# A change to a kernel

A Trainium2 kernel in raw Bass. Each change is traced through the code before it is run; then its result is given, and at the end why.

## The inputs

From the reference program:

~~~python
D_MODEL = 1024
BATCH = 1
SEQ = 1024
DEPTH = 2
GRID_W = 64
CTX_LEN = 256
N_EVEN = (DEPTH + 1) // 2
N_ODD = DEPTH // 2
RET_HEADS = 4
RET_DK = 128
RET_DV = 128
RET_CHUNK = 128
CONV_CH = D_MODEL // 2
CONV_WIDTH = 31
MLA_HEADS = 8
MLA_Q_LORA = D_MODEL // 2
MLA_KV_LORA = D_MODEL // 4
MLA_NOPE = 128
MLA_ROPE = 64
MLA_V = 128
MLA_QK = MLA_NOPE + MLA_ROPE
ATTN_BLOCK = 128
N_EXPERTS = 16
EC_CAPACITY_FACTOR = 2
EXPERT_FF = 1024
ROPE_BASE = 10000.0
EPS = 1e-6
A_QK = RET_HEADS * RET_DK
A_V = RET_HEADS * RET_DV
EVEN_SPLIT = (A_QK, 2 * A_QK, 2 * A_QK + A_V, 2 * A_QK + 2 * A_V, 2 * A_QK + 3 * A_V, 2 * A_QK + 3 * A_V + CONV_CH)
EVEN_IN = 2 * A_QK + 3 * A_V + 2 * CONV_CH
EVEN_MIX = A_V + CONV_CH
ODD_SPLIT = (MLA_Q_LORA, MLA_Q_LORA + MLA_KV_LORA)
ODD_IN = MLA_Q_LORA + MLA_KV_LORA + MLA_ROPE
ODD_MIX = MLA_HEADS * MLA_V
kernel_name = "hybrid_retention_conv_mla_ecmoe_dit"
~~~

The reference program's inputs, by name, type and shape:

~~~text
x: float32 [1, 1024, 1024]
c: float32 [1, 1024]
ctx: float32 [1, 256, 1024]
c_ctx: float32 [1024]
mod_w: float32 [2, 1024, 6144]
mod_b: float32 [2, 6144]
norm1_g: float32 [2, 1024]
norm2_g: float32 [2, 1024]
ev_w_in: float32 [1, 1024, 3584]
ret_decay_f: float32 [1, 4]
ret_decay_b: float32 [1, 4]
ret_gn_g: float32 [1, 512]
conv_w: float32 [1, 31, 512]
conv_b: float32 [1, 512]
conv_ln_g: float32 [1, 512]
conv_ln_b: float32 [1, 512]
ev_w_out: float32 [1, 1024, 1024]
od_w_in: float32 [1, 1024, 832]
mla_q_a_g: float32 [1, 512]
mla_kv_a_g: float32 [1, 256]
mla_w_uq: float32 [1, 512, 1536]
mla_w_ukv: float32 [1, 256, 2048]
mla_qk_g_q: float32 [1, 192]
mla_qk_g_k: float32 [1, 192]
od_w_out: float32 [1, 1024, 1024]
router_w: float32 [2, 1024, 16]
moe_w_gate: float32 [2, 16, 1024, 1024]
moe_w_up: float32 [2, 16, 1024, 1024]
moe_w_down: float32 [2, 16, 1024, 1024]
~~~

## The kernel

This version passes the check below. Parts that the changes do not touch are left out, as marked.

~~~python
from contextlib import ExitStack
import concourse.bass as bass
from concourse import mybir
F32 = mybir.dt.float32
F32R = mybir.dt.float32r
U32 = mybir.dt.uint32
ALU = mybir.AluOpType
ACT = mybir.ActivationFunctionType
AX = mybir.AxisListType
P = 128
D = 1024
KD = D // P
SEQ = 1024
CTX = 256
XT = SEQ // P
CT = CTX // P
NT = XT + CT
TOK = SEQ + CTX
HALF = D // 2
BANK = 512
# ... lines 21 to 33 left out
EVC = 7
# ... lines 35 to 37 left out
NOPE = 128
ROPE = 64
QKD = NOPE + ROPE
# ... lines 41 to 43 left out
NE = 16
FF = 1024
FB = FF // P
CAPX = 2 * SEQ // NE
CAPC = 2 * CTX // NE
PW = KD * 256
PIECE = KD * 512
PIECES = 6
HALVES = 2 * PIECES
RING = 4
# ... lines 54 to 59 stand in the diff
    def __call__(self, name):
        s = self.nc.alloc_semaphore(self.stage + "_" + name)
        self.held.append(s)
        return s
    def pair(self, name):
        return [self(name + "0"), self(name + "1")]
    def release(self):
        self.nc.clear_and_free_semaphores(self.held)
        self.nc.all_engine_barrier()
def tiles_of(nc, st, stage):
    def tile(name, shape, dt=F32):
        return st.enter_context(nc.sbuf_tensor(stage + "_" + name, shape, dt))
    return tile
class Carve:
    def __init__(self, ring, at):
        self.ring, self.at = ring, at
    def __call__(self, width):
        piece = self.ring[:, self.at:self.at + width]
        self.at += width
        assert self.at <= EVC * 2 * PW
        return piece
def rows(dram, t, n=P):
# ... lines 82 to 84 left out
def mod_row(mod_d, stream, layer, which):
    a = layer * NMOD + which * D
    return mod_d[stream, a:a + D].partition_broadcast(P)
class At:
    def __init__(self, i, b):
        self.i, self.b, self.t = i, b, 2 * i + b
    def plus(self, n):
        return At(self.i + (self.b + n) // 2, (self.b + n) % 2)
    def exists(self, n):
        return not isinstance(self.i, int) or 0 <= self.t < n
    def stream(self):
        return int(isinstance(self.i, int) and self.t >= XT)
def run(eng, step, pairs, lo, hi):
    for i in range(lo):
        step(At(i, 0))
        step(At(i, 1))
    if hi > lo:
        with eng.Fori(lo, hi) as i:
            step(At(i, 0))
            step(At(i, 1))
    for i in range(max(lo, hi), pairs):
        step(At(i, 0))
        step(At(i, 1))
def transpose_tile(nc, g, bank, src, blocks=range(KD)):
    for n, k in enumerate(blocks):
        last = nc.tensor.transpose(g.psum[:, bank + n // 4, (n % 4) * P:(n % 4 + 1) * P],
                                   src[:, k * P:(k + 1) * P], g.ident[:, :])
# ... lines 112 to 117 left out
def per_head(col, width, n=HEADS):
    return col.unsqueeze(2).to_broadcast([P, n, width])
def rope_steps(nc, pool, signal, base, out, src, cs, tmp, parts, seg):
# ... lines 121 to 132 left out
    nc.gpsimd.tensor_tensor(out, out, tmp, ALU.add).then_inc(signal, 1)
# ... lines 134 to 158 left out
def front(nc, io, g, conv):
    with ExitStack() as st:
        tile = tiles_of(nc, st, "fr")
        sem = Signals(nc, "fr")
# ... lines 163 to 179 left out
        arow, brow = ([yf[:, (2 * m + n) * D:(2 * m + n + 1) * D] for m in range(2)] for n in range(2))
# ... lines 181 to 185 left out
        ssq, ms, rstd = ([tile(f"{n}{b}", [P, 1]) for b in range(2)] for n in ("ssq", "ms", "rstd"))
        g0_in = [sem(f"g0_in{k}") for k in range(KD)]
        raw_in, x_in, cs_in = sem.pair("raw_in"), sem.pair("x_in"), sem.pair("cs_in")
# ... lines 189 to 194 left out
        squared, rstd_set, scaled, h_set = sem("squared"), sem("rstd_set"), sem("scaled"), sem("h_set")
        h_turned, hh_set, hl_set = sem("h_turned"), sem("hh_set"), sem("hl_set")
# ... lines 197 to 210 left out
        def before(steps, s):
# ... lines 212 to 215 left out
        with nc.Block() as block:
            @block.sync
            def _(sp):
                def load_x(t):
                    if t >= 2:
                        sp.wait_ge(scaled, t)
                    sp.dma_start(x[t % 2], rows(io["tok"], t)).then_inc(x_in[t % 2], 16)
# ... lines 223 to 487 left out
            def _(dve):
# ... lines 489 to 591 left out
                done = 0
# ... lines 593 to 614 left out
def retention(nc, io, g, conv):
    with ExitStack() as st:
        tile = tiles_of(nc, st, "re")
        sem = Signals(nc, "re")
        dirs = range(2)
        TREC = 4 * HALF
# ... lines 621 to 624 left out
        carve = Carve(g.ring, NT * TREC)
# ... lines 626 to 646 left out
        scored, masked, qx_set, kz_set, kv_sum, out_sum, state_set, stat, root, shift, normed, gated, added = (
# ... lines 648 to 659 left out
        with nc.Block() as block:
# ... lines 661 to 761 left out
            def _(dve):
# ... lines 763 to 799 left out
                def moments(i, d):
                    dve.wait_ge(out_sum[d], i + 1)
                    if i:
                        dve.wait_ge(root[d], 2 * i - 1)
# ... lines 804 to 809 left out
                def shifted(i, d):
                    dve.wait_ge(root[d], 2 * i + 2)
# ... lines 812 to 847 left out
            def _(pool):
# ... lines 849 to 855 left out
                def gated_output(i, d):
# ... lines 857 to 866 left out
                    nc.gpsimd.tensor_tensor(total[t], total[t], xh[d][:, :], ALU.add).then_inc(added[d], 1)
                def roots(i, d):
                    pool.wait_ge(stat[d], 2 * HEADS * (i + 1))
                    if i:
                        pool.wait_ge(root[d], 2 * i)
                    nc.gpsimd.tensor_scalar(ve[d][:, :], mv[d][:, :, 1], EPS, None, ALU.add).then_inc(root[d], 1)
                    pool.wait_ge(root[d], 2 * i + 1)
                    if i:
                        pool.wait_ge(normed[d], i)
                    nc.gpsimd.tensor_tensor(rs[d][:, :], ve[d][:, :], g.mhalf[:, 0:HEADS], ALU.pow).then_inc(root[d], 1)
# ... lines 877 to 879 left out
                for i in range(NT):
# ... lines 881 to 885 left out
                    nc.gpsimd.tensor_scalar(cve[:, :], cmv[:, 1:2], EPS, None, ALU.add).then_inc(c_root, 1)
# ... lines 887 to 900 left out
            def _(act):
# ... lines 902 to 922 left out
                def normalise(i, d):
# ... lines 924 to 928 left out
                    for h in range(HEADS):
                        c = slice(h * P, (h + 1) * P)
# ... lines 931 to 934 left out
                for i in range(NT):
# ... lines 936 to 947 left out
                    for j in range(4):
                        c = slice(j * P, (j + 1) * P)
# ... lines 950 to 952 left out
                    normalise(i, 0)
                normalise(NT - 1, 1)
        sem.release()
def mixer_out(nc, io, g, layer):
    even = layer == 0
    nt = NT if even else XT
    streams = 2 if even else 1
    src = io["tok"] if even else io["x1_d"]
    res = io["x1_d"] if even else io["out"]
# ... lines 962 to 968 stand in the diff
        x = [carve(D) for b in range(2)]
        h = [carve(D) for b in range(2)]
        y = carve(D)
        hT = carve(D)
        ret = [carve(HALF) for b in range(2)]
        w_high, w_low = tile("w_high", [P, WOUT], F32R), tile("w_low", [P, WOUT], F32R)
        mix_high, mix_low = ([tile(f"{n}{b}", [P, D], F32R) for b in range(2)] for n in ("mix_high", "mix_low"))
        ssq, ms, rstd, nmax, esum, rsm = (tile(n, [P, 1]) for n in ("ssq", "ms", "rstd", "nmax", "esum", "rsm"))
        ex, aff = tile("ex", [P, NE]), tile("aff", [P, NE])
        gain_in, a_made = sem("gain_in"), sem("a_made")
        x_in, mix_in, r_in = sem.pair("x_in"), sem.pair("mix_in"), sem.pair("r_in")
        x_out, h_out = sem.pair("x_out"), sem.pair("h_out")
        r_turned = sem("r_turned")
        mix_set = sem("mix_set")
        wh_set, wl_set = sem("wh_set"), sem("wl_set")
        high_set = sem("high_set")
        split = sem("split")
        summed = sem("summed")
        y_set, x_set = sem("y_set"), sem("x_set")
        squared, root = sem("squared"), sem("root")
        scaled, h_set = sem("scaled"), sem("h_set")
        h_turned = sem("h_turned")
        hT_set, routed = sem("hT_set"), sem("routed")
        max_set, exp_set, inv_set, aff_set = sem("max_set"), sem("exp_set"), sem("inv_set"), sem("aff_set")
        aff_turned, affT_set = sem("aff_turned"), sem("affT_set")
        wh, wl = (w[:, :].rearrange("p (k n) -> p k n", k=KD) for w in (w_high, w_low))
# ... lines 995 to 1001 stand in the diff
            return slice(32 * (t // 4), 32 * (t // 4) + NE)
        with nc.Block() as block:
            @block.sync
            def _(sp):
                if even:
                    sp.dma_start(gn[:, :], io["ret_gn_g"]).then_inc(gn_in, 16)
                for b in range(2):
                    sp.sem_inc(x_out[b], 16)
                    sp.sem_inc(h_out[b], 16)
                def load_mix(a):
                    b = a.b
                    if even:
                        if later(a, 1):
                            sp.wait_ge(r_turned, a.t)
                            settle(sp, g)
                        sp.dma_start(ret[b], rows(io["mix_d"], a.t)[:, 0:HALF]).then_inc(r_in[b], 16)
                    sp.wait_ge(split, a.t + 1)
                    settle(sp, g)
                    if even:
                        sp.dma_start(mix[b][:, HALF:D], rows(io["mix_d"], a.t)[:, HALF:D]).then_inc(mix_in[b], 16)
                    else:
                        sp.dma_start(mix[b], rows(io["mix_d"], a.t)).then_inc(mix_in[b], 16)
                def load_x(a):
                    sp.wait_ge(x_out[a.b], 16 * (a.i + 1))
                    settle(sp, g)
                    if later(a, 1):
                        sp.wait_ge(scaled, a.t - 1)
                    settle(sp, g)
                    sp.dma_start(x[a.b], rows(src, a.t)).then_inc(x_in[a.b], 16)
                def step(a):
                    if a.plus(2).exists(nt):
                        load_mix(a.plus(2))
                    sp.wait_ge(x_set, a.t + 1)
                    settle(sp, g)
                    sp.dma_start(rows(res, a.t), x[a.b]).then_inc(x_out[a.b], 16)
                    sp.wait_ge(h_set, a.t + 1)
                    settle(sp, g)
                    sp.dma_start(rows(io["h_d"], a.t), h[a.b]).then_inc(h_out[a.b], 16)
                    if a.plus(2).exists(nt):
                        load_x(a.plus(2))
                for b in range(2):
                    load_mix(At(0, b))
                for which, dst in ((G1, grow), (SC2, arow), (SH2, brow)):
                    for s in range(streams):
                        sp.dma_start(dst[s], mod_row(io["mod_d"], s, layer, which)).then_inc(gain_in, 16)
                    if which == G1:
# ... lines 1048 to 1053 stand in the diff
                    sp.wait_ge(h_out[b], 16 * (nt // 2 + 1))
            @block.tensor
            def _(pe):
                pe.sem_inc(r_turned, 1)
                pe.sem_inc(summed, 2)
                pe.sem_inc(h_turned, 2)
                pe.wait_ge(g.wout_in, g.wout_count[layer])
                turn_idle(nc, g, 6, 16)
                def turn_r(a):
                    pe.wait_ge(r_in[a.b], 16 * (a.i + 1))
                    if later(a):
                        pe.wait_ge(mix_set, a.t)
                    transpose_tile(nc, g, 0, ret[a.b], range(4)).then_inc(r_turned, 1)
                def step(a):
                    for c in range(2):
                        if c == 1 and even and a.plus(1).exists(nt):
                            turn_r(a.plus(1))
                        if a.exists(nt):
                            if c == 0:
                                pe.wait_ge(split, a.t + 3)
                                if later(a, 1):
                                    pe.wait_ge(y_set, a.t - 1)
                            products = ((mix_high, wh), (mix_high, wl), (mix_low, wh))
                            for k in range(KD):
                                if not later(a) and c == 0 and k % 2 == 0:
                                    pe.wait_ge(wl_set, k // 2 + 1)
                                for n, (x_part, w_part) in enumerate(products):
                                    last = nc.tensor.matmul(g.psum[:, 1 + 2 * a.b + c, :],
                                                            x_part[a.b][:, k * P:(k + 1) * P],
                                                            w_part[:, k, c * BANK:(c + 1) * BANK],
                                                            start=(k == 0 and n == 0), stop=(k == KD - 1 and n == 2))
                            if c == 1:
                                last.then_inc(summed, 1)
                        p = a.plus(-1)
                        if c == 0 and p.exists(nt):
                            pe.wait_ge(h_set, p.t + 1)
                            if later(p):
                                pe.wait_ge(hT_set, p.t)
                            transpose_tile(nc, g, 5, h[p.b]).then_inc(h_turned, 1)
                        p = a.plus(-2)
                        if c == 0 and p.exists(nt):
                            pe.wait_ge(aff_set, p.t + 1)
                            nc.tensor.transpose(g.psum[0:NE, 7, P:2 * P], aff[:, :], g.ident[:, :]).then_inc(
                                aff_turned, 1)
                    p = a.plus(-1)
                    if p.exists(nt):
                        pe.wait_ge(hT_set, p.t + 1)
                        if later(p):
                            pe.wait_ge(affT_set, p.t)
                        for k in range(KD):
                            last = nc.tensor.matmul(g.psum[:, 7, 0:NE], hT[:, k * P:(k + 1) * P],
                                                    g.router[:, k * NE:(k + 1) * NE], start=(k == 0), stop=(k == KD - 1))
                        last.then_inc(routed, 1)
                if even:
                    turn_r(At(0, 0))
                pe.wait_ge(wh_set, 1)
                turn_idle(nc, g, 6, 24)
                run(pe, step, nt // 2 + 1, nt // 2 + 1, 0)
            @block.vector
            def _(dve):
                dve.sem_inc(split, 2)
                def low_w(n, c):
                    dve.wait_ge(wh_set, n + 1)
                    if even and n < 2:
                        for k in range(2 * n, 2 * n + 2):
                            last = nc.vector.scalar_tensor_tensor(wl[:, k, :], g.ring[:, k * D:(k + 1) * D], gn[:, k:k + 1],
                                                                  wh[:, k, :].bitcast(F32), ALU.mult, ALU.subtract)
                    else:
                        last = nc.vector.tensor_tensor(w_low[:, c], g.ring[:, c], w_high[:, c].bitcast(F32), ALU.subtract)
                    last.then_inc(wl_set, 1)
                def low(a):
                    dve.wait_ge(high_set, a.t + 1)
                    nc.vector.tensor_tensor(mix_low[a.b][:, :], mix[a.b], mix_high[a.b][:, :].bitcast(F32),
                                            ALU.subtract).then_inc(split, 1)
                low_w(0, w_pieces[0])
                low_w(1, w_pieces[1])
                low(At(0, 0))
                low_w(2, w_pieces[2])
                low_w(3, w_pieces[3])
                dve.wait_ge(gain_in, 16 * (3 * streams + 1))
# ... lines 1134 to 1173 stand in the diff
                    pool.wait_ge(squared, a.t + 1)
                    settle(pool, g)
                    nc.gpsimd.tensor_scalar(ms[:, :], ssq[:, :], 1.0 / D, EPS, ALU.mult, ALU.add).then_inc(root, 1)
                    pool.wait_ge(root, 2 * a.t + 1)
                    if later(a):
                        pool.wait_ge(scaled, a.t)
                    nc.gpsimd.tensor_tensor(rstd[:, :], ms[:, :], g.mhalf[:, 0:1], ALU.pow).then_inc(root, 1)
                nc.gpsimd.memset(g.affT[:, :], -1.0).then_inc(affT_clear, 1)
                run(pool, step, nt // 2, 1, nt // 2 - 1)
            @block.scalar
            def _(act):
                act.wait_ge(g.wout_in, g.wout_count[layer])
                if even:
                    act.wait_ge(gn_in, 16)
                def high_w(n, c):
                    if even and n < 2:
                        for k in range(2 * n, 2 * n + 2):
                            last = nc.scalar.activation(wh[:, k, :], g.ring[:, k * D:(k + 1) * D], ACT.Copy,
                                                        scale=gn[:, k:k + 1])
                    else:
                        last = nc.scalar.copy(w_high[:, c], g.ring[:, c])
# ... lines 1195 to 1199 left out
                def high(a):
                    act.wait_ge(mix_in[a.b], 16 * (a.i + 1))
                    if even:
                        act.wait_ge(mix_set, a.t + 1)
                    act.wait_ge(summed, a.t + 1)
                    nc.scalar.copy(mix_high[a.b][:, :], mix[a.b]).then_inc(high_set, 1)
                def step(a):
                    b = a.b
                    p = a.plus(-1)
                    if p.exists(nt):
                        act.wait_ge(h_turned, p.t + 3)
                        if later(p):
                            act.wait_ge(routed, p.t)
                        nc.scalar.copy(hT, g.psum[:, 5:7, :].rearrange("p a n -> p (a n)")).then_inc(hT_set, 1)
                    q = a.plus(-2)
                    if q.exists(nt):
                        act.wait_ge(aff_turned, q.t + 1)
                        r, c0 = strip(q.t), P * (q.t % 4)
                        if q.t == 0:
                            act.wait_ge(affT_clear, 1)
                        nc.scalar.copy(g.affT[r, c0:c0 + P], g.psum[0:NE, 7, P:2 * P]).then_inc(affT_set, 1)
                    if even and a.plus(1).exists(nt):
                        copy_r(a.plus(1))
                    if a.plus(1).exists(nt):
                        high(a.plus(1))
                    if a.exists(nt):
                        act.wait_ge(x_set, a.t + 1)
                        if later(a):
                            act.wait_ge(root, 2 * a.t - 1)
                        nc.scalar.activation(sq, x[b], ACT.Square, accum_out=ssq[:, :]).then_inc(squared, 1)
                    if p.exists(nt):
                        act.wait_ge(max_set, p.t + 1)
                        if later(p):
                            act.wait_ge(aff_set, p.t)
                        nc.scalar.activation(ex[:, :], g.psum[:, 7, 0:NE], ACT.Exp, bias=nmax[:, 0:1],
                                             accum_out=esum[:, :]).then_inc(exp_set, 1)
                high_w(0, w_pieces[0])
                high_w(1, w_pieces[1])
                if even:
                    copy_r(At(0, 0))
                high(At(0, 0))
# ... lines 1241 to 1243 left out
                run(act, step, nt // 2 + 1, nt // 2 + 1, 0)
                act.wait_ge(affT_set, nt)
        sem.release()
def load_piece(sp, io, g, expert, i):
    settle(sp, g)
    sp.dma_start(g.ring[:, i * PIECE:(i + 1) * PIECE], rows(io["moe_w"], expert * PIECES + i)).then_inc(g.piece_in[i], 16)
def load_later(sp, io, g, part):
    w = KD * (QL + KVL + ROPE)
    if part == 0:
        for j in range(4):
            c = slice(j * w // 4, (j + 1) * w // 4)
            sp.dma_start(g.ring[:, c], io["od_w_in"][:, c]).then_inc(g.later_in[j], 16)
        sp.dma_start(g.ring[:, w:w + D], io["norm1_g"][1].partition_broadcast(P)).then_inc(g.later_rows_in, 16)
    else:
        for m, which in enumerate((SC1, SH1)):
# ... lines 1259 to 1273 stand in the diff
        four = tile("four", [NE, 2, P])
        off = tile("off", [P, 1])
        found, rank_set, turned, chosen, tabled, off_in = (
            sem(n) for n in ("found", "rank_set", "turned", "chosen", "tabled", "off_in"))
        with nc.Block() as block:
# ... lines 1279 to 1299 stand in the diff
                if ctx:
                    for m, table in enumerate((idx, val)):
                        nc.vector.tensor_copy(four[:, m, :].rearrange("e (q t) -> e q t", q=4),
                                              table[64:64 + NE, 0:CAPC].unsqueeze(1).to_broadcast([NE, 4, CAPC])).then_inc(
                                                  rank_set, 1)
                dve.wait_ge(turned, 1)
                nc.vector.tensor_copy(both[:, :, 0:48], g.psum[:, 0, 0:128].rearrange("p (m n) -> p m n", m=2)[:, :, 0:48]
                                      ).then_inc(chosen, 1)
                dve.wait_ge(chosen, 1)
                ia, ib, va, vb = both[:, 0, 0:NE], both[:, 0, 32:48], both[:, 1, 0:NE], both[:, 1, 32:48]
                nc.vector.tensor_tensor(better[:, :], va, vb, ALU.is_ge).then_inc(chosen, 1)
                nc.vector.scalar_tensor_tensor(step[:, :], ia, float(-half), ib, ALU.add, ALU.subtract).then_inc(chosen, 1)
# ... lines 1312 to 1315 left out
                nc.vector.scalar_tensor_tensor(step[:, :], step[:, :], float(half), ib, ALU.add, ALU.add).then_inc(chosen, 1)
                dve.wait_ge(chosen, 5)
                nc.vector.tensor_copy(g.idx_x[:, :], step[:, :]).then_inc(tabled, 1)
                if ctx:
                    nc.vector.tensor_copy(g.gate_c[:, :], g.psum[:, 1, NE:2 * NE]).then_inc(tabled, 1)
                    nc.vector.tensor_scalar(g.idx_c[:, :], g.psum[0:CAPC, 1, 0:NE], float(SEQ), None,
                                            ALU.add).then_inc(tabled, 1)
                dve.wait_ge(off_in, 16)
                if ctx:
                    nc.vector.tensor_scalar(g.idx_s[:, :], g.psum[:, 1, 0:NE], 4.0, off[:, 0:1],
                                            ALU.mult, ALU.add).then_inc(tabled, 1)
            @block.tensor
            def _(pe):
                pe.wait_ge(rank_set, 6 if ctx else 4)
# ... lines 1330 to 1336 left out
def experts(nc, io, g, layer):
    ctx = layer == 0
    acc = io["x1_d"] if layer == 0 else io["out"]
    base = 16 * NE * layer
    with ExitStack() as st:
        tile = tiles_of(nc, st, f"ex{layer}")
        sem = Signals(nc, f"ex{layer}")
        whi = [tile(f"whi{n}", [P, 4, BANK], F32R) for n in range(RING)]
        wlo = [tile(f"wlo{n}", [P, 4, BANK], F32R) for n in range(RING)]
        carve = Carve(g.ring, PIECES * PIECE)
        xs, ys, h, grow = (carve(D) for n in range(4))
# ... lines 1348 to 1351 left out
        x_turned, xh_set, x_set = sem("x_turned"), sem("xh_set"), sem("x_set")
        hi_set, lo_set, half = sem("hi_set"), sem("lo_set"), sem("half")
        sil_set, h_set = sem("sil_set"), sem("h_set")
        h_turned, hh_set, hl_set = sem("h_turned"), sem("hh_set"), sem("hl_set")
        y_set = sem("y_set")
# ... lines 1357 to 1368 left out
        with nc.Block(no_gpsimd_drain=True) as block:
            @block.sync
            def _(sp):
                sp.dma_start(grow[:, :], mod_row(io["mod_d"], 0, layer, G2)).then_inc(row_in, 16)
# ... lines 1373 to 1396 left out
            def _(pool):
                def gather(dst, idx, e, done):
                    pool.indirect_dma_start(dst[:, :], None, io["h_d"],
                                            bass.IndirectOffsetOnAxis(ap=idx[:, e:e + 1], axis=0)).then_inc(done, 16)
                def add(dst, idx, e, src, done):
                    pool.indirect_dma_start(dst, bass.IndirectOffsetOnAxis(ap=idx[:, e:e + 1], axis=0), src[:, :], None,
                                            compute_op=ALU.add).then_inc(done, 16)
# ... lines 1404 to 1411 left out
                for e in range(NE):
# ... lines 1413 to 1419 left out
                    pool.wait_ge(y_set, 2 * e + 2)
# ... lines 1421 to 1427 left out
            def _(pe):
# ... lines 1429 to 1440 left out
                def turn_h(e, q):
                    pe.wait_ge(h_set, 4 * e + 2 * q + 2)
# ... lines 1443 to 1445 left out
                    last.then_inc(h_turned, 1)
# ... lines 1447 to 1474 left out
                def products(e, m):
                    i, b = ORDER[m]
                    pe.wait_ge(lo_set, HALVES * e + m + 1)
                    if m < 2:
                        pe.wait_ge(x_set, 2 * e + m + 1)
# ... lines 1480 to 1496 left out
                def step(e, final=False):
                    for m in range(HALVES):
                        products(e, m)
                        if ctx and m in (3, 7):
                            context_up(e, m // 4)
                        if ctx and m == 10:
                            context_down(e)
                        if m == 4:
                            turn_h(e, 0)
                        if m == 7 and not final:
                            turn_x(e + 1)
                        if m == 8:
                            turn_h(e, 1)
                        if ctx and m == 9:
                            turn_c(e, final)
# ... lines 1512 to 1552 left out
                def step(e, final=False):
                    for i in range(3):
                        high(e, 4 + 2 * i)
                        silu(e, i)
                        high(e, 5 + 2 * i)
                    high_h(e, 0)
                    high(e, 10)
                    silu(e, 3)
                    high(e, 11)
                    if ctx:
                        silu_c(e)
                    if not final:
                        high_x(e + 1)
                    high_h(e, 1)
                    if ctx:
                        if not final:
                            copy_xc(e + 1)
                        copy_hc(e)
                    if not final:
                        for m in range(HALVES, HALVES + RING):
                            high(e, m)
# ... lines 1574 to 1626 left out
                def step(e, final=False):
                    for i in range(3):
                        low(e, 4 + 2 * i)
                        gated(e, i)
                        low(e, 5 + 2 * i)
                    low_h(e, 0)
                    low(e, 10)
                    gated(e, 3)
                    low(e, 11)
                    if ctx:
                        gated_c(e)
                    if not final:
                        low_x(e + 1)
                    low_h(e, 1)
                    if not final:
                        low(e, 12)
                        low(e, 13)
                    out(e, 0)
                    if not final:
                        low(e, 14)
                    if ctx:
                        out_c(e)
                    out(e, 1)
                    if not final:
                        low(e, 15)
# ... lines 1652 to 1690 left out
        return max(s for s, step in enumerate(self.steps) if step[:2] == (kind, h)) + 1
def latent_attention(nc, io, g):
# ... lines 1693 to 1698 left out
    with ExitStack() as st:
        tile = tiles_of(nc, st, "la")
        sem = Signals(nc, "la")
# ... lines 1702 to 1715 left out
        arow, brow = ([g.ring[:, rows_at + (2 * m + s) * D:rows_at + (2 * m + s + 1) * D] for s in range(2)]
# ... lines 1717 to 1741 left out
        ssq, ms, rstd = ([tile(f"{n}{b}", [P, 1]) for b in range(2)] for n in ("ssq", "ms", "rstd"))
# ... lines 1743 to 1747 left out
        nraw, nmax, esum, inv = (g.ring[:, small_at + 28 + n:small_at + 29 + n] for n in range(4))
        x_in = sem.pair("x_in")
        a_made, small_in, gq_set, cs_in = (sem(n) for n in ("a_made", "small_in", "gq_set", "cs_in"))
        wh_set, wl_set, wlp_set = sem("wh_set"), sem("wl_set"), sem("wlp_set")
        squared, rstd_set, scaled, h_set = sem("squared"), sem("rstd_set"), sem("scaled"), sem("h_set")
        h_turned, hh_set, hl_set = sem("h_turned"), sem("hh_set"), sem("hl_set")
# ... lines 1754 to 1761 left out
        scored, max_raw, max_set, exp_set, inv_set, normed = (sem(n) for n in (
            "scored", "max_raw", "max_set", "exp_set", "inv_set", "normed"))
        turned, copied_a, copied_v, summed, o_set = (sem(n) for n in ("turned", "copied_a", "copied_v", "summed", "o_set"))
# ... lines 1765 to 1784 left out
        with nc.Block() as block:
# ... lines 1786 to 1837 left out
            def _(pe):
# ... lines 1839 to 1864 left out
                def place(s):
                    before = s - 1 if bank(s) == bank(s - 1) else s - 2
# ... lines 1867 to 1968 left out
            def _(act):
# ... lines 1970 to 2016 left out
                def place(s):
# ... lines 2018 to 2027 left out
                    if make is not None:
                        c0, width = first_col(make), QKD if hd.steps[make][0] == "q" else NOPE
# ... lines 2030 to 2104 left out
            def _(dve):
# ... lines 2106 to 2207 left out
                for n in range(units + 2):
# ... lines 2209 to 2211 left out
                    if mid:
                        dve.wait_ge(scored, p + 1)
                        nc.vector.tensor_reduce(nraw[:, :], scores(p), AX.X, ALU.max, negate=True).then_inc(max_raw, 1)
                        dve.wait_ge(max_raw, p + 1)
                        if p:
                            dve.wait_ge(exp_set, p)
                        nc.vector.tensor_scalar(nmax[:, :], nraw[:, :], hrq[p // XT % 2][:, p % XT:p % XT + 1], None,
                                                ALU.mult).then_inc(max_set, 1)
# ... lines 2220 to 2223 left out
                    if mid:
                        dve.wait_ge(exp_set, p + 1)
                        nc.vector.reciprocal(inv[:, :], esum[:, :]).then_inc(inv_set, 1)
                        dve.wait_ge(inv_set, p + 1)
# ... lines 2228 to 2240 left out
            def _(pool):
# ... lines 2242 to 2245 left out
                def root(p):
                    b = p % 2
                    pool.wait_ge(squared, p + 1)
                    if p >= 2:
                        pool.wait_ge(scaled, p - 1)
                    settle(pool, g)
                    nc.gpsimd.tensor_scalar(ms[b][:, :], ssq[b][:, :], 1.0 / D, EPS, ALU.mult, ALU.add).then_inc(rstd_set, 1)
                    pool.wait_ge(rstd_set, 2 * p + 1)
                    nc.gpsimd.tensor_tensor(rstd[b][:, :], ms[b][:, :], g.mhalf[:, 0:1], ALU.pow).then_inc(rstd_set, 1)
                def latent_root(p):
# ... lines 2256 to 2259 left out
                    nc.gpsimd.tensor_scalar(lms[:, 0:1], lss[:, 0:1], 1.0 / QL, EPS, ALU.mult, ALU.add).then_inc(lat_root, 1)
                    nc.gpsimd.tensor_scalar(lms[:, 1:2], lss[:, 1:2], 1.0 / KVL, EPS, ALU.mult, ALU.add).then_inc(lat_root, 1)
                    pool.wait_ge(lat_root, 3 * p + 2)
                    nc.gpsimd.tensor_tensor(lrs[:, :], lms[:, :], g.mhalf[:, 0:2], ALU.pow).then_inc(lat_root, 1)
                def rope(signal, n, out, src, t):
# ... lines 2265 to 2271 left out
                    if out.shape[1] == ROPE:
                        nc.gpsimd.tensor_tensor(out, ta[:, :], tb[:, :], ALU.add).then_inc(signal, 1)
                    else:
                        nc.gpsimd.tensor_tensor(out.rearrange("p (c n) -> p c n", c=2),
                                                ta[:, :].unsqueeze(1).to_broadcast([P, 2, ROPE]),
                                                tb[:, :].unsqueeze(1).to_broadcast([P, 2, ROPE]), ALU.add).then_inc(signal, 1)
                    pool.wait_ge(signal, n + 4)
                def base(p):
# ... lines 2280 to 2282 left out
                    nc.gpsimd.tensor_scalar(pse[:, t:t + 1], pss[:, t:t + 1], QKD * EPS, None, ALU.add).then_inc(based, 1)
# ... lines 2284 to 2286 left out
                def step(make):
                    if make >= len(hd.steps):
                        return
                    kind, h, t = hd.steps[make]
                    b = make % 3
                    n = hd.chained[make - 1] if make else 0
                    keys, pe, twice = taken[:, b, 0:NOPE], taken[:, b, 192:256], taken[:, b, 512:640]
                    pool.wait_ge(sq_set, make + 1)
                    settle(pool, g)
                    if kind == "k":
                        nc.gpsimd.tensor_scalar(hm[:, b:b + 1], ss[:, b:b + 1], pse[:, t:t + 1], 1.0 / QKD,
                                                ALU.add, ALU.mult).then_inc(chain, 1)
                        nc.gpsimd.tensor_tensor(keys, keys, gq[:, 0:NOPE], ALU.mult).then_inc(chain, 1)
                        pool.wait_ge(chain, n + 1)
                        nc.gpsimd.tensor_tensor(hr[:, b:b + 1], hm[:, b:b + 1], g.mhalf[:, 0:1], ALU.pow).then_inc(chain, 1)
                        pool.wait_ge(chain, n + 3)
                        settle(pool, g)
                        nc.gpsimd.tensor_scalar(keys, keys, hr[:, b:b + 1], None, ALU.mult).then_inc(chain, 1)
                        nc.gpsimd.tensor_scalar(twice.rearrange("p (c n) -> p c n", c=2),
                                                kbase[:, t, :].unsqueeze(1).to_broadcast([P, 2, ROPE]), hr[:, b:b + 1], None,
                                                ALU.mult).then_inc(chain, 1)
                    else:
                        nc.gpsimd.tensor_scalar(hm[:, b:b + 1], ss[:, b:b + 1], 1.0 / QKD, EPS,
                                                ALU.mult, ALU.add).then_inc(chain, 1)
                        pool.wait_ge(chain, n + 1)
                        nc.gpsimd.tensor_tensor(hrq[h % 2][:, t:t + 1], hm[:, b:b + 1], g.mhalf[:, 0:1],
                                                ALU.pow).then_inc(chain, 1)
                        nc.gpsimd.tensor_tensor(qpg[:, :], pe, gq[:, NOPE:], ALU.mult).then_inc(chain, 1)
                        pool.wait_ge(chain, n + 3)
                        rope(chain, n + 3, twice, qpg[:, :], t)
# ... lines 2317 to 2342 left out
class Shared:
    def __init__(self, nc, st):
        self.nc = nc
        def tile(name, shape, dt=F32):
            return st.enter_context(nc.sbuf_tensor(name, shape, dt))
# ... lines 2348 to 2350 left out
        self.psum = st.enter_context(nc.psum_tensor("psum", [P, 8, BANK], F32))
# ... lines 2352 to 2357 left out
        self.piece_in = [nc.alloc_semaphore(f"piece_in{j}") for j in range(PIECES)]
    def after_front(self):
        tile = self.tile
        self.ring_at = self.nc.sbuf_base
        self.ring = tile("ring", [P, EVC * 2 * PW])
        self.router = tile("router", [P, KD * NE])
        self.idx_x, self.idx_c = tile("idx_x", [CAPX, NE], U32), tile("idx_c", [CAPC, NE], U32)
        self.gate_x, self.gate_c = tile("gate_x", [CAPX, NE]), tile("gate_c", [P, NE])
        self.idx_s = tile("idx_s", [P, NE], U32)
class Conv:
    def __init__(self, nc, st):
        self.y = st.enter_context(nc.sbuf_tensor("conv_y", [P, 4, YW], F32, side="right"))
        self.u = st.enter_context(nc.sbuf_tensor("conv_u", [P, 4, UW], F32, side="right"))
def build(nc, io):
    with ExitStack() as st:
        g = Shared(nc, st)
        with ExitStack() as inner:
            conv = Conv(nc, inner)
            front(nc, io, g, conv)
            g.after_front()
            retention(nc, io, g, conv)
        for layer in range(DEPTH):
# ... lines 2380 to 2386 stand in the diff
def lay_out(inputs, np):
    a = {k: np.asarray(v) for k, v in inputs.items()}
    def k_rows(w):
        k, n = w.shape
        return np.ascontiguousarray(w.reshape(k // P, P, n).transpose(1, 0, 2).reshape(P, -1))
    def by_head(w):
        k, n = w.shape
        return w.reshape(k // P, P, AH, n // AH).transpose(1, 2, 0, 3).reshape(P, -1)
    def chunks(w, width):
        k, n = w.shape
        return np.ascontiguousarray(
            w.reshape(k // P, P, n // width, width).transpose(2, 1, 0, 3).reshape(n // width * P, -1))
    pos = np.arange(SEQ)
    axis = [pos // 64, pos % 64]
    def rope(dim, pad):
# ... lines 2402 to 2407 left out
        ctx = np.concatenate([np.ones((pad, dim)), np.zeros((pad, dim))], axis=1)
        return np.concatenate([t, ctx]).astype(np.float32)
# ... lines 2410 to 2417 left out
    dn = a["moe_w_down"].reshape(DEPTH * NE, FB, P, 2, BANK).transpose(0, 3, 2, 1, 4).reshape(DEPTH * NE, 2, P, PIECE)
# ... lines 2419 to 2450 left out
    arrays, io = {}, {}
    for name, value in lay_out(inputs, np).items():
        arrays["in_" + name] = np.ascontiguousarray(value)
        io[name] = nc.dram_tensor("in_" + name, value.shape, F32, kind="ExternalInput").ap()
    for name, shape in _SCRATCH.items():
        io[name] = nc.dram_tensor(name, shape, F32, kind="Internal").ap()
# ... lines 2457 to 2460 left out
~~~

## The check

Each version is built for the chip and then run in the instruction-level simulator with its race detector on. The run must end, and the outputs must be finite and agree with the reference within bounds. A version can fail by a data race, a semaphore race, a deadlock, NaN or inf, wrong values, a read of memory that it has not written, or a refusal by the build. The simulator fills memory that was never written with NaN and refuses most reads of bytes that still belong to an earlier tile.

## Change 1, to the kernel above

~~~diff
--- before.py
+++ after.py
@@ -54,6 +54,7 @@
 ORDER = [(i, b) for i in range(4) for b in range(2)] + [(4, 0), (5, 0), (4, 1), (5, 1)]
 TAKEN = [2, 4, 6, 8, 11, 12]
 WOUT = KD * D
+EARLY = 3
 class Signals:
     def __init__(self, nc, stage):
         self.nc, self.stage, self.held = nc, stage, []
@@ -962,7 +963,7 @@
     with ExitStack() as st:
         tile = tiles_of(nc, st, f"mo{layer}")
         sem = Signals(nc, f"mo{layer}")
-        carve = Carve(g.ring, WOUT)
+        carve = Carve(g.ring, EVC * 2 * PW - (16 if even else 13) * D)
         arow, brow, grow = ([carve(D) for s in range(streams)] for n in range(3))
         sq = carve(D)
         mix = [carve(D) for b in range(2)]
@@ -995,7 +996,7 @@
         gn = tile("gn", [P, HEADS])
         gn_in = sem("gn_in")
         w_pieces = [slice(n * WOUT // 4, (n + 1) * WOUT // 4) for n in range(4)]
-        affT_clear = sem("affT_clear")
+        affT_clear, found = sem("affT_clear"), sem("found")
         def later(a, n=0):
             return not (isinstance(a.i, int) and a.t <= n)
         def strip(t):
@@ -1048,6 +1049,9 @@
                         for b in range(2):
                             load_x(At(0, b))
                 sp.dma_start(sq, io["norm2_g"][layer].partition_broadcast(P)).then_inc(gain_in, 16)
+                sp.wait_ge(wl_set, 4)
+                for i in range(EARLY):
+                    load_piece(sp, io, g, layer * NE, i)
                 run(sp, step, nt // 2, 0, XT // 2 - 1)
                 for b in range(2):
                     sp.wait_ge(x_out[b], 16 * (nt // 2 + 1))
@@ -1134,40 +1138,72 @@
                 for s in range(streams):
                     nc.vector.scalar_tensor_tensor(arow[s], arow[s], 1.0, sq, ALU.add, ALU.mult).then_inc(a_made, 1)
                 dve.wait_ge(a_made, streams)
+                def sort_x(r0, r1):
+                    for r in range(r0, r1):
+                        best_eight(nc, g, dve, found, r, slice(0, 48), BANK)
+                def residual(a):
+                    b, s = a.b, a.stream()
+                    dve.wait_ge(summed, a.t + 3)
+                    if later(a):
+                        dve.wait_ge(x_set, a.t)
+                    banks = g.psum[:, 1 + 2 * b:3 + 2 * b, :].rearrange("p a n -> p (a n)")
+                    nc.vector.tensor_tensor(y, banks, grow[s], ALU.mult).then_inc(y_set, 1)
+                    dve.wait_ge(y_set, a.t + 1)
+                    dve.wait_ge(x_in[b], 16 * (a.i + 1))
+                    nc.vector.tensor_tensor(x[b], x[b], y, ALU.add).then_inc(x_set, 1)
+                def peak(p):
+                    dve.wait_ge(routed, p.t + 1)
+                    nc.vector.tensor_reduce(nmax[:, :], g.psum[:, 7, 0:NE], AX.X, ALU.max, negate=True).then_inc(max_set, 1)
+                def norm(a):
+                    b, s = a.b, a.stream()
+                    dve.wait_ge(root, 2 * a.t + 2)
+                    dve.wait_ge(h_turned, a.t + 1)
+                    dve.wait_ge(h_out[b], 16 * (a.i + 1))
+                    nc.vector.scalar_tensor_tensor(h[b], x[b], rstd[:, 0:1], arow[s], ALU.mult, ALU.mult).then_inc(scaled, 1)
+                    dve.wait_ge(scaled, a.t + 1)
+                    nc.vector.tensor_tensor(h[b], h[b], brow[s], ALU.add).then_inc(h_set, 1)
+                def affinity(p):
+                    dve.wait_ge(exp_set, p.t + 1)
+                    nc.vector.reciprocal(rsm[:, :], esum[:, :]).then_inc(inv_set, 1)
+                    dve.wait_ge(inv_set, p.t + 1)
+                    if later(p):
+                        dve.wait_ge(aff_turned, p.t)
+                    nc.vector.tensor_scalar(aff[:, :], ex[:, :], rsm[:, 0:1], None, ALU.mult).then_inc(aff_set, 1)
                 def step(a):
-                    b, s = a.b, a.stream()
                     if a.plus(1).exists(nt):
                         low(a.plus(1))
                     if a.exists(nt):
-                        dve.wait_ge(summed, a.t + 3)
-                        if later(a):
-                            dve.wait_ge(x_set, a.t)
-                        banks = g.psum[:, 1 + 2 * b:3 + 2 * b, :].rearrange("p a n -> p (a n)")
-                        nc.vector.tensor_tensor(y, banks, grow[s], ALU.mult).then_inc(y_set, 1)
-                        dve.wait_ge(y_set, a.t + 1)
-                        dve.wait_ge(x_in[b], 16 * (a.i + 1))
-                        nc.vector.tensor_tensor(x[b], x[b], y, ALU.add).then_inc(x_set, 1)
+                        residual(a)
                     p = a.plus(-1)
                     if p.exists(nt):
-                        dve.wait_ge(routed, p.t + 1)
-                        nc.vector.tensor_reduce(nmax[:, :], g.psum[:, 7, 0:NE], AX.X, ALU.max,
-                                                negate=True).then_inc(max_set, 1)
+                        peak(p)
                     if a.exists(nt):
-                        dve.wait_ge(root, 2 * a.t + 2)
-                        dve.wait_ge(h_turned, a.t + 1)
-                        dve.wait_ge(h_out[b], 16 * (a.i + 1))
-                        nc.vector.scalar_tensor_tensor(h[b], x[b], rstd[:, 0:1], arow[s], ALU.mult,
-                                                       ALU.mult).then_inc(scaled, 1)
-                        dve.wait_ge(scaled, a.t + 1)
-                        nc.vector.tensor_tensor(h[b], h[b], brow[s], ALU.add).then_inc(h_set, 1)
+                        norm(a)
                     if p.exists(nt):
-                        dve.wait_ge(exp_set, p.t + 1)
-                        nc.vector.reciprocal(rsm[:, :], esum[:, :]).then_inc(inv_set, 1)
-                        dve.wait_ge(inv_set, p.t + 1)
-                        if later(p):
-                            dve.wait_ge(aff_turned, p.t)
-                        nc.vector.tensor_scalar(aff[:, :], ex[:, :], rsm[:, 0:1], None, ALU.mult).then_inc(aff_set, 1)
-                run(dve, step, nt // 2 + 1, 1, nt // 2 - 1)
+                        affinity(p)
+                if even:
+                    run(dve, step, XT // 2, 1, XT // 2 - 1)
+                    step(At(XT // 2, 0))
+                    before, last = At(XT // 2, 0), At(XT // 2, 1)
+                    dve.wait_ge(affT_set, XT)
+                    sort_x(0, 4)
+                    peak(before)
+                    sort_x(4, 5)
+                    affinity(before)
+                    residual(last)
+                    sort_x(5, 8)
+                    norm(last)
+                    sort_x(8, 12)
+                    peak(last)
+                    sort_x(12, 13)
+                    affinity(last)
+                    sort_x(13, CAPX // 8)
+                    dve.wait_ge(affT_set, NT)
+                    for r in range(CAPC // 8):
+                        best_eight(nc, g, dve, found, CAPX // 8 + r, slice(64, 64 + NE), CTX)
+                    dve.wait_ge(found, 3 * (CAPX + CAPC) // 8)
+                else:
+                    run(dve, step, nt // 2 + 1, 1, nt // 2 - 1)
             @block.gpsimd
             def _(pool):
                 def step(a):
@@ -1259,15 +1295,26 @@
             for s in range(2):
                 a = g.later_rows + (2 * m + s) * D
                 sp.dma_start(g.ring[:, a:a + D], mod_row(io["mod_d"], s, 1, which)).then_inc(g.later_rows_in, 16)
+def best_eight(nc, g, dve, found, done, rows, width):
+    r = done % (CAPX // 8)
+    a, v, i = (x[rows, c] for x, c in ((g.affT, slice(0, width)), (g.val, slice(8 * r, 8 * r + 8)),
+                                       (g.best, slice(8 * r, 8 * r + 8))))
+    if done:
+        dve.wait_ge(found, 3 * done)
+    nc.vector.max(v, a).then_inc(found, 1)
+    dve.wait_ge(found, 3 * done + 1)
+    nc.vector.max_index(i, v, a).then_inc(found, 1)
+    dve.wait_ge(found, 3 * done + 2)
+    nc.vector.match_replace(a, v, a, -1.0).then_inc(found, 1)
 def routing(nc, io, g, layer):
     ctx = layer == 0
     nr = 32 * (3 - layer) - NE
     half = SEQ // 2
-    rounds, rounds_c = CAPX // 8, CAPC // 8
+    rounds = CAPX // 8
     with ExitStack() as st:
         tile = tiles_of(nc, st, f"ro{layer}")
         sem = Signals(nc, f"ro{layer}")
-        val, idx = tile("val", [nr, CAPX]), tile("idx", [nr, CAPX], U32)
+        val, idx = g.val, g.best
         rank = tile("rank", [48, 2, CAPX])
         both = tile("both", [P, 2, 64])
         better, step = tile("better", [P, NE]), tile("step", [P, NE])
@@ -1279,21 +1326,14 @@
             @block.sync
             def _(sp):
                 sp.dma_start(off[:, :], io["ctx_off"]).then_inc(off_in, 16)
-                for i in range(PIECES):
+                for i in range(EARLY, PIECES):
                     load_piece(sp, io, g, layer * NE, i)
             @block.vector
             def _(dve):
-                for r in range(rounds):
-                    n = nr if r < rounds_c else 48
-                    a, v, i = g.affT[0:n, :], val[0:n, 8 * r:8 * r + 8], idx[0:n, 8 * r:8 * r + 8]
-                    if r:
-                        dve.wait_ge(found, 3 * r)
-                    nc.vector.max(v, a).then_inc(found, 1)
-                    dve.wait_ge(found, 3 * r + 1)
-                    nc.vector.max_index(i, v, a).then_inc(found, 1)
-                    dve.wait_ge(found, 3 * r + 2)
-                    nc.vector.match_replace(a, v, a, -1.0).then_inc(found, 1)
-                dve.wait_ge(found, 3 * rounds)
+                if not ctx:
+                    for r in range(rounds):
+                        best_eight(nc, g, dve, found, r, slice(0, nr), BANK)
+                    dve.wait_ge(found, 3 * rounds)
                 for m, table in enumerate((idx, val)):
                     nc.vector.tensor_copy(rank[0:32, m, :], table[0:32, :]).then_inc(rank_set, 1)
                     nc.vector.tensor_copy(rank[32:48, m, :], table[32:48, ::-1]).then_inc(rank_set, 1)
@@ -2380,7 +2420,10 @@
             if layer == 1:
                 latent_attention(nc, io, g)
             with ExitStack() as inner:
-                g.affT = inner.enter_context(nc.sbuf_tensor(f"affT{layer}", [32 * (3 - layer) - NE, BANK], F32))
+                nr = 32 * (3 - layer) - NE
+                g.affT = inner.enter_context(nc.sbuf_tensor(f"affT{layer}", [nr, BANK], F32))
+                g.val = inner.enter_context(nc.sbuf_tensor(f"val{layer}", [nr, CAPX], F32))
+                g.best = inner.enter_context(nc.sbuf_tensor(f"best{layer}", [nr, CAPX], U32))
                 mixer_out(nc, io, g, layer)
                 routing(nc, io, g, layer)
             experts(nc, io, g, layer)
~~~

### Trace

1. Hunks in order.
 - `EARLY = 3`: a new constant.
 - `carve = Carve(g.ring, EVC * 2 * PW - (16 if even else 13) * D)`: moves every carved row buffer of the mixer.
 - `affT_clear, found = ...`: a new semaphore `found` in the mixer.
 - SP: `sp.wait_ge(wl_set, 4)`, then `load_piece` for pieces 0 to 2 into ring columns 0 to 12287, on `g.piece_in[0..2]`.
 - DVE: the step is split into `residual`, `peak`, `norm` and `affinity`. For the even layer the last tiles are unrolled with `sort_x` between them.
 - `best_eight` is new; it touches `g.affT`, `g.val`, `g.best` and `found`.
 - `routing`: uses the `g` tables, loads pieces 3 to 5, and sorts only in layer 1.
 - `build`: `val` and `best`, `[nr, 128]`, now live beside `affT`.

2. Does the carve fit and stay off the early pieces? The ring has 7·2·2048 = 28672 columns. Even layer: start 28672 − 16384 = 12288. The rows are arow, brow and grow 6, sq 1, mix 2, x 2, h 2, y 1, hT 1, ret 1, so 16·D, ending at 28672 exactly. Odd layer: start 15360 with 3+1+2+2+2+1+1+1 = 13·D, also ending at 28672. Pieces 0 to 2 end at 12288. They touch without overlapping.

3. Can a piece overwrite `wout` before it is split? `wout` is in columns 0 to 8191, read by ACT in `high_w` and by DVE in `low_w`. `low_w` begins `dve.wait_ge(wh_set, n + 1)` and ends `last.then_inc(wl_set, 1)`, so `wl_set` 4 follows both engines' reads of all four pieces. The ACT queue and the DVE queue are each strict FIFO, and the unmarked first half of a pair precedes the marked one. Columns 8192 to 12287 have no user in this stage. That wait closes the overwrite.

4. Does SP waiting on `wl_set` block its own producers? DVE reaches the fourth `low_w` after `low(At(0, 0))`, which needs `high_set` 1. That needs `mix_in[0]` and, through `copy_r`, `r_in[0]`. SP issues both `load_mix(At(0, b))` before the new wait, and `split` starts at 2, so `split >= a.t + 1` holds for tiles 0 and 1. Nothing from an SP step is needed. No cycle appears here.

5. Space: `val` and `best` add 512 B each per partition during the mixer. Growth is 1 KiB and the shared tiles are partly left out, so no total is formed.

6. Is `best_eight` equivalent? For x, `done` 0 to 15 uses rows 0 to 47 and width 512, with r equal to `done`. For ctx, `done` 16 to 19 gives r 0 to 3, rows 64 to 79, width 256; the other columns of those rows hold −1 from the memset, so the top values are unchanged. Semaphore values run 0, 1, 2, 3, up to 60, which matches `3 * (CAPX + CAPC) // 8` = 3·160/8 = 60. Rows 48 to 63 of `val` are now unwritten in layer 0. The printed readers take `table[0:32]`, `table[32:48]` and `table[64:64 + NE]`, none of them in that gap.

7. Do the sorts meet ACT's writes to `affT`? `strip` puts tiles 0 to 3 on rows 0 to 15, 4 to 7 on rows 32 to 47, and 8 and 9 on rows 64 to 79. `dve.wait_ge(affT_set, XT)` covers the first eight tiles, and the memset precedes them through `affT_clear`. ACT's later writes are on other partitions, and the ctx sort waits `affT_set` 10.

8. Loops on DVE, even layer, nt = 10. `run(dve, step, 4, 1, 3)` gives tiles 0 and 1, loop pairs i = 1 and 2 (tiles 2 to 5), then tiles 6 and 7. `step(At(4, 0))` is tile 8: `low(9)`, `residual(8)`, `peak(7)`, `norm(8)`, `affinity(7)`. Values afterwards: `split` 12, `x_set` 9, `max_set` 8, `h_set` 9, `aff_set` 8.

9. Can `affT_set` reach 8 now, with tile 9 not yet added? ACT writes tile 7 in its step 9. PE in step 9 needs `split` 12 (met), `y_set` 8 (it is 9), `h_set` 9 (met) and `aff_set` 8 (met), so it transposes h of tile 8 and aff of tile 7. ACT step 9 then needs `h_turned` 8 + 3 = 11, which is the preset 2 plus nine transposes, and `routed` 8, given at the end of PE step 8. It copies `hT` (`hT_set` 9), passes `aff_turned` 8 and brings `affT_set` to 8. DVE passes the wait and runs `sort_x(0, 4)`.

10. `peak(before)`, tile 8, needs `routed` 9. PE ends step 9 with `p = a.plus(-1)`, waiting `hT_set` 9 (met) and `affT_set` 8 (met), so `routed` becomes 9 and DVE sets `max_set` to 9. `sort_x(4, 5)` follows.

11. Next on DVE is `affinity(before)`: `dve.wait_ge(exp_set, p.t + 1)`, which is `exp_set >= 9`. Who gives the ninth? Only the ACT instruction `ACT.Exp ... .then_inc(exp_set, 1)` for p = 8, in ACT step 9. What stands before it in that step? After the `affT` copy, `a.plus(1)` is tile 10 and does not exist, so `copy_r` and `high` are skipped. Tile 9 does exist, so `act.wait_ge(x_set, a.t + 1)` asks for `x_set >= 10`, and the Exp comes after that wait and the Square.

12. Who raises `x_set` to 10? Only `residual`, once per tile; tile t makes it t + 1. It is 9 after `residual(8)`. Its own `dve.wait_ge(x_set, a.t)` confirms that there is no preset. The tenth is `residual(last)`, which the new code places after `affinity(before)`:
`affinity(before)`
`residual(last)`
DVE therefore stands at `exp_set >= 9` with `residual(9)` behind it, while ACT stands at `x_set >= 10` with Exp(8) behind it.

13. Could a left-out line break the ring? The ACT step is printed whole, and so is every DVE line from `step` to the end of the branch. The gap after `high(At(0, 0))` lies before ACT's `run`, and an extra `exp_set` increment there would spoil every earlier count, where `affinity(p)` relies on p + 1 exactly. In the removed order, tile 9's step did the residual before tile 8's affinity, so ACT was released; the change swaps those two. The Trainium skill's page "TensorE: Matmul & The Clock Gate" states that ACT and DVE are strict FIFO, so neither engine can pass its wait.

14. Remaining places. In the odd branch, `run(dve, step, nt // 2 + 1, 1, nt // 2 - 1)` keeps the old order. In `routing` for layer 1, `best_eight` covers rows 0 to 47 for 16 rounds, and `found` ends at 48. For layer 0 it starts at `rank_set`. Neither is reached before the stall.

15. Weighing. The carve, the early loads and the sort tables show no fault on the printed lines. The one fault is the cycle between DVE's `affinity(8)` and ACT's `x_set` wait in step 9 of the layer 0 mixer. It depends on no timing and so is met on every schedule. The forecast is a deadlock there.

Verdict before the run: it deadlocks (chance of passing: 3 in 100).

### Result

The version deadlocked.

~~~text
DeadlockException: Deadlock detected!
simulate(): machine quiescent with 6 timeline(s) still parked — deadlock:
  Core 0: ACT waits for DVE, DVE waits for ACT.
  The program has branches, so an instruction said to be still to come may never run.
  Core 0: ACT is stuck at I-7337 (EventSemaphore, just before kernel.py:1265): mo0_x_set (Sem135) is 9 and must be >= 10. DVE I-6998 (TensorTensor, kernel.py:1153) would add 1, but comes 6 instructions after I-6989, where DVE is stuck.
  Core 0: DVE is stuck at I-6989 (Reciprocal, kernel.py:1167): mo0_exp_set (Sem144) is 8 and must be >= 9. ACT I-7341 (Activation, kernel.py:1270) would add 1, but comes 3 instructions after I-7337, where ACT is stuck; 1 more instruction would add to it.
  Core 0: SP is stuck at I-5923 (EventSemaphore, just before kernel.py:1037): mo0_x_set (Sem135) is 9 and must be >= 10. DVE I-6998 (TensorTensor, kernel.py:1153) would add 1, but comes 6 instructions after I-6989, where DVE is stuck.
  Core 0: PE is stuck at I-6735 (EventSemaphore, just before kernel.py:111): mo0_h_set (Sem139) is 9 and must be >= 10. DVE I-7022 (TensorTensor, kernel.py:1164) would add 1, but comes 18 instructions after I-6989, where DVE is stuck.
  Core 0: PL is stuck at I-7158 (EventSemaphore, just before kernel.py:1212): mo0_squared (Sem136) is 9 and must be >= 10. ACT I-7338 (Activation, kernel.py:1265) would add 1, but comes 1 instruction after I-7337, where ACT is stuck.
~~~

## Trying a fix

Steps 11 and 12 found this. DVE's `Reciprocal` in `affinity(before)` holds `mo0_exp_set` at 8 of 9; ACT holds `mo0_x_set` at 9 of 10. SP, PE and PL wait behind them. With ACT's order left as it is, `residual(last)` must precede `affinity(before)`; in the change, only that order is at fault.

~~~diff
--- before.py
+++ after.py
@@ -1189,7 +1189,7 @@
                     sort_x(0, 4)
                     peak(before)
+                    residual(last)
                     sort_x(4, 5)
                     affinity(before)
-                    residual(last)
                     sort_x(5, 8)
                     norm(last)
~~~

`residual(last)` needs `summed` 12, `x_set` 9 and `x_in[1]` 80, none of which awaits `affinity(8)`. It raises `x_set` to 10, so ACT passes Square and, with `max_set` 9, Exp(8). `norm(last)`, `peak(last)` and `affinity(last)` then find their counts, and `affT_set` reaches 10. No count or space total changes. The remaining risk is a fault hidden behind the stall, in the early piece loads, layer 0 routing or left-out lines. Chance of passing: 88 in 100.

The patched version passed the check.

The run confirms that the tail of layer 0's mixer completes and that the outputs pass; the patched version was not run on a chip. The patch cures the fault: ACT receives the increment it needs before DVE waits on ACT. It adds no wait and keeps the early loads and the sorts. It gives up the old placing of `sort_x(4, 5)` and `affinity(before)` ahead of `residual(last)`. The cycle could also be opened on ACT, by placing the Exp of tile 8 ahead of the wait for `x_set` and the Square of tile 9; that was not run.

## Why change 1 failed

A wait closes a cycle when its increment stands, on the other engine, behind a wait for something placed later on the waiting engine. The code's waits give that cycle, and the skill page's statement that ACT and DVE are strict FIFO keeps either engine from passing its wait.

Before the change, `step` ran tile 9's residual ahead of tile 8's affinity, which protected the pair. A chip would hang as well (not run), since the cycle depends on no timing.

The trace in hindsight. Steps 11 and 12 decided it, and the message bears them out. The counts they start from hold on a recount: step 8's `split` 2 + 10 = 12, `x_set` 9, `max_set` 8 and `aff_set` 8, and step 9's `h_turned` 2 + 9 = 11.

Step 13 touched left-out lines, but only to place the gap before ACT's `run`; the result agrees with it.

The deadlock alone left open the carve, the early pieces and the merged tables of steps 2 to 7. The patched version keeps all of them and passes, so the simulator accepts them together, though no run tested one alone. The trace named no second fault, and none showed.

To carry over. When a pipelined step is unrolled and its parts are reordered on one engine, check for each wait on that engine, moved or not, that the increment it needs does not stand, directly or through further engines, behind a wait on a part placed later on that engine. Here the previous tile's affinity needed the next tile's residual first.
